# A change to a kernel

A Trainium2 kernel in raw Bass. Each change is traced through the code before it is run; then its result is given, and at the end why.

## The inputs

From the reference program:

~~~python
D_MODEL = 1024
BATCH = 1
SEQ = 1024
DEPTH = 1
DEC_BATCH = 1
DEC_SEQ = 64
PAST_LEN = 256
CHUNK = 64
HEAD_DIM = 64
N_FOX_HEADS = 8
N_SWA_HEADS = 8
N_SWA_KV = 2
SWA_GROUP = N_SWA_HEADS // N_SWA_KV
WINDOW = 128
WIN_CHUNKS = WINDOW // CHUNK
Q_BLOCK = 128
FOX_W = N_FOX_HEADS * HEAD_DIM
SWA_QW = N_SWA_HEADS * HEAD_DIM
SWA_KVW = N_SWA_KV * HEAD_DIM
MIX_W = FOX_W + SWA_QW
PROJ_W = 3 * FOX_W + N_FOX_HEADS + SWA_QW + 2 * SWA_KVW
N_GROUPS = 4
EXPERTS_PER_GROUP = 8
N_EXPERTS = N_GROUPS * EXPERTS_PER_GROUP
TOP_K = 2
D_EXPERT = 128
FORGET_BIAS = 4.0
EPS = 1e-6
SCALE = HEAD_DIM ** -0.5
F32 = jnp.float32
kernel_name = 'hybrid_fox_swa_hmoe_stream_step'
_drawn_inputs = setup_inputs
def setup_inputs(seed: int = 0) -> dict:
    key = jax.random.key(seed)
    ks = jax.random.split(key, 24)
    nrm = jax.random.normal
    L = DEPTH
    return {
        'x_prompt': nrm(ks[0], (BATCH, SEQ, D_MODEL), F32),
        'x_sample': nrm(ks[1], (DEC_BATCH, DEC_SEQ, D_MODEL), F32),
        'cache_fox_k': nrm(ks[2], (L, DEC_BATCH, PAST_LEN, N_FOX_HEADS, HEAD_DIM), F32),
        'cache_fox_v': nrm(ks[3], (L, DEC_BATCH, PAST_LEN, N_FOX_HEADS, HEAD_DIM), F32),
        'cache_fox_logf': jax.nn.log_sigmoid(FORGET_BIAS + nrm(ks[4], (L, DEC_BATCH, PAST_LEN, N_FOX_HEADS), F32)),
        'cache_swa_k': nrm(ks[5], (L, DEC_BATCH, WINDOW, N_SWA_KV, HEAD_DIM), F32),
        'cache_swa_v': nrm(ks[6], (L, DEC_BATCH, WINDOW, N_SWA_KV, HEAD_DIM), F32),
        'g_mix_norm': 1.0 + 0.02 * nrm(ks[7], (L, D_MODEL), F32),
        'w_in': nrm(ks[8], (L, D_MODEL, PROJ_W), F32) * D_MODEL ** -0.5,
        'b_forget': FORGET_BIAS + 0.1 * nrm(ks[9], (L, N_FOX_HEADS), F32),
        'swa_sinks': 0.5 * nrm(ks[10], (L, N_SWA_HEADS), F32),
        'g_fox_out': 1.0 + 0.02 * nrm(ks[11], (L, FOX_W), F32),
        'g_swa_out': 1.0 + 0.02 * nrm(ks[12], (L, SWA_QW), F32),
        'w_out': nrm(ks[13], (L, MIX_W, D_MODEL), F32) * MIX_W ** -0.5,
        'g_ffn_norm': 1.0 + 0.02 * nrm(ks[14], (L, D_MODEL), F32),
        'w_router_group': nrm(ks[15], (L, D_MODEL, N_GROUPS), F32) * D_MODEL ** -0.5,
        'b_router_group': 0.01 * nrm(ks[16], (L, N_GROUPS), F32),
        'w_router_expert': nrm(ks[17], (L, D_MODEL, N_EXPERTS), F32) * D_MODEL ** -0.5,
        'b_router_expert': 0.01 * nrm(ks[18], (L, N_EXPERTS), F32),
        'w_gate': nrm(ks[19], (L, N_EXPERTS, D_MODEL, D_EXPERT), F32) * D_MODEL ** -0.5,
        'w_up': nrm(ks[20], (L, N_EXPERTS, D_MODEL, D_EXPERT), F32) * D_MODEL ** -0.5,
        'w_down': nrm(ks[21], (L, N_EXPERTS, D_EXPERT, D_MODEL), F32) * D_EXPERT ** -0.5,
        'g_final': 1.0 + 0.02 * nrm(ks[22], (D_MODEL,), F32),
    }
def setup_inputs(seed=0):
    import zlib
    import numpy as np
    out = dict(_drawn_inputs(seed))
    spreads = {}
    factors = {'g_fox_out': 2.974,
     'b_router_group': 24.112,
     'b_router_expert': 5.239,
     'g_final': 7.943,
     'g_swa_out': 6.109,
     'g_ffn_norm': 4.204}
    for name, (base, spread) in spreads.items():
        noise = np.random.default_rng([zlib.crc32(name.encode()), seed]).standard_normal(out[name].shape)
        drawn = base * np.exp(spread * noise) if base else spread * noise
        out[name] = jnp.asarray(drawn.astype(out[name].dtype))
    for name, factor in factors.items():
        out[name] = (out[name] * factor).astype(out[name].dtype)
    return out
~~~

## The kernel

This version passes the check below. Parts that the changes do not touch are left out, as marked.

~~~python
from contextlib import ExitStack
import concourse.bass as bass
import numpy as np
from concourse import mybir
F32 = mybir.dt.float32
F32R = mybir.dt.float32r
BF16 = mybir.dt.bfloat16
I32 = mybir.dt.int32
ALU = mybir.AluOpType
ACT = mybir.ActivationFunctionType
AX = mybir.AxisListType
P = 128
# ... lines 13 to 20 left out
NH = 8
# ... lines 22 to 32 left out
BIG = 1.0e30
# ... lines 34 to 39 left out
def build(nc, t):
    ctx = ExitStack()
    with ctx:
        def sb(name, shape, dt=F32):
            return ctx.enter_context(nc.sbuf_tensor(name, shape, dt))
        def sem(name):
            return ctx.enter_context(nc.semaphore(name))
# ... lines 47 to 74 left out
        sqT = [cut(big, at + u * NT * P, NT * P) for u in range(2)]
        at += 2 * NT * P
        sprob = [cut(big, at + u * 4 * P, 2, 2 * P) for u in range(2)]
# ... lines 78 to 166 left out
        identb, causal, before, onesb = (cb[:, n * P:(n + 1) * P] for n in range(4))
# ... lines 168 to 185 left out
        nm = sb("nm", [P, 16])
        rs = sb("rs", [P, 16])
# ... lines 188 to 190 left out
        over = sb("over", [1, NOVER + 1], I32)
        ps = [ctx.enter_context(nc.psum_tensor(f"ps{b}", [P, 1024], F32)) for b in range(4)]
        bank = [ps[b // 2][:, 512 * (b % 2):512 * (b % 2) + 512] for b in range(8)]
        h_dram = nc.dram_tensor("h_rows", (TOK, D), F32, kind="Internal").ap()
        y_dram = nc.dram_tensor("y_rows", (2 * TOK, D), F32, kind="Internal").ap()
        id_dram = nc.dram_tensor("id_rows", (P * NTILES, 2), I32, kind="Internal").ap()
        names = """const_in gain_in small_in wf_in cache_in kv_out w_out_in g_late_in eps_set
            square_done rms_done rstd_done xn_done xT_done xh_done xl_done wg_hi_set wg_lo_set proj_done evac_v evac_s
            lf_v lf_s c_mm c_ready wo_hi_set wo_lo_set
            pad_set aug_set kv_staged st_T st_copied_s st_copied_v qk_done nmax_done exp_done pT_a pT_b cp_a cp_b pv_done o_done recip
            s_aug s_staged s_kT s_kcp s_qT_T s_qT_cp s_qk s_nm s_nmc s_exp s_sexp s_pT s_cpv s_cps s_pv s_rc s_od
            o_stat o_rms o_rstd on_done oT_done oTh_done oTl_done om_done x2_done h_stat h_rms h_rstd h_done h_out_a h_out_b hT_done hT_copied r_done
            r_step r_exp r_mask r_mm r_id id_init id_out id_in
            pool_went idx_set dst_set g_done gT_done gT_cs gT_cv gu_done e_done ev_step hid_done hidT_done hidT_cp dn_done y_cs y_cv hg_set
            v_idx v_g v_w v_gT v_gTc v_gu v_e v_s v_hid v_hT v_hTc v_dn v_y v_out experts_done
            f_acc f_stat f_rms f_rstd f_fin f_out_a f_out_b""".split()
        s = {n: sem(n) for n in names}
        wg_in = [sem(f"wg_in{u}") for u in range(2)]
        x_in = [sem(f"x_in{u}") for u in range(2)]
        xr_in = [sem(f"xr_in{u}") for u in range(2)]
        w_in_slot = [sem(f"w_in_slot{k}") for k in range(NSLOT)]
        g_in = [sem(f"g_in{u}") for u in range(4)]
        y_out = [sem(f"y_out{u}") for u in range(2)]
        y_in = [sem(f"y_in{u}") for u in range(2)]
        x_rows = t["x_prompt"].rearrange("a s d -> (a s) d")
        xs_rows = t["x_sample"].rearrange("a s d -> (a s) d")
        w_in_dram = t["w_in"].rearrange("l (p c) n -> p (l c) n", c=C)
        def wg_cols(g):
            at_ = g * WG + (NH if g >= FOX_G else 0)
            return w_in_dram[:, :, at_:at_ + WG]
        def wg_dest(g, i):
            to, c0 = (fox_t, g * WG) if g < FOX_G else (swa_t, (g - FOX_G) * WG)
            return to[:, i, c0:c0 + WG]
        def row(ap, n):
            return ap.rearrange("(a n) -> a n", a=1).broadcast_to([P, n])
        EVAC_V, EVAC_S = 3 + (NG * NT + 1) // 2, 3 + NG * NT // 2
        STEPS = [(u, i) for u in range(2) for i in range(NT)]
        NS = len(STEPS)
        nblk = [i + 1 for i in range(NP_T)] + [1 + PAST // P]
        TWO = [i for i in range(NT) if nblk[i] > 4]
# ... lines 231 to 237 stand in the diff
        def skeytile(i, b):
            return i - 1 + b if i < SAMPLE else [NT, SAMPLE][b]
        block = ctx.enter_context(nc.Block())
        @block.sync
        def _(sp):
            sp.dma_start(x[0], x_rows[0:P, :]).then_inc(x_in[0], 16)
            sp.dma_start(g0[:, :], row(t["g_mix_norm"].rearrange("l d -> (l d)"), D)).then_inc(s["gain_in"], 16)
            sp.dma_start(cf[:, :], t["const_f"]).then_inc(s["const_in"], 16)
            sp.dma_start(wg_raw[0], wg_cols(0)).then_inc(wg_in[0], 16)
            sp.dma_start(wf_raw, w_in_dram[:, :, QKV:QKV + NH]).then_inc(s["wf_in"], 16)
            sp.dma_start(x[1], x_rows[P:2 * P, :]).then_inc(x_in[1], 16)
            small_loads = [
                (cb[:, :], t["const_b"]), (ci[:, :], t["const_i"]), (cr[:, :], t["const_r"]),
                (bf[:, :], row(t["b_forget"].rearrange("l d -> (l d)"), NH)),
                (sraw[:, :], row(t["swa_sinks"].rearrange("l d -> (l d)"), NH)),
                (br[:, 0:GRP], row(t["b_router_group"].rearrange("l d -> (l d)"), GRP)),
                (br[:, GRP:GRP + NE], row(t["b_router_expert"].rearrange("l d -> (l d)"), NE)),
                (wr_t[:, :, 0:GRP], t["w_router_group"].rearrange("l (p c) n -> p (l c) n", c=C)),
                (wr_t[:, :, GRP:GRP + NE], t["w_router_expert"].rearrange("l (p c) n -> p (l c) n", c=C)),
                (lf_t[:, NT:NK, :], t["cache_fox_logf"].rearrange("l b (t p) h -> p (l b t) h", p=P)),
                (g1[:, 0:512], row(t["g_fox_out"].rearrange("l d -> (l d)"), 512)),
                (g1[:, 512:D], row(t["g_swa_out"].rearrange("l d -> (l d)"), 512)),
            ]
            for dst, src in small_loads:
                sp.dma_start(dst, src).then_inc(s["small_in"], 16)
            with sp.Fori(1, NP_T // 2) as j:
                for u in range(2):
                    sp.wait_ge(s["xn_done"], j * 2 + (u - 1))
                    sp.dma_start(x[u], x_rows[ds(j * 2 * P + u * P, P), :]).then_inc(x_in[u], 16)
            sp.wait_ge(s["xn_done"], NT - 2)
            sp.dma_start(x[0][0:DEC, :], xs_rows).then_inc(x_in[0], 16)
            sp.wait_ge(s["xn_done"], NT)
            for g in range(1, NG):
                if g >= 2:
                    sp.wait_ge(s["proj_done"], NT * (g - 1))
                sp.dma_start(wg_raw[g % 2], wg_cols(g)).then_inc(wg_in[g % 2], 16)
            sp.wait_ge(s["evac_v"], EVAC_V)
            sp.wait_ge(s["evac_s"], EVAC_S)
            sp.dma_start(ck[:, :, 0:NH * DH], t["cache_fox_k"].rearrange("l b (t p) h d -> p (l b t) (h d)", p=P)).then_inc(s["cache_in"], 16)
            sp.dma_start(cv[:, :, :], t["cache_fox_v"].rearrange("l b (t p) h d -> p (l b t) (h d)", p=P)).then_inc(s["cache_in"], 16)
# ... lines 278 to 481 left out
        def _(act):
# ... lines 483 to 486 left out
            def norm(i, j, u):
# ... lines 488 to 492 left out
                act.activation(st[:, 2 + u:3 + u], st[:, u:u + 1], ACT.Sqrt, bias=eps[:, 0:1], scale=1.0 / D).then_inc(s["rms_done"], 1)
# ... lines 494 to 539 left out
            act.activation(lz[:, n:2 * n], lz[:, 2 * n:3 * n], ACT.Exp, scale=-1.0).then_inc(s["lf_s"], 1)
            act.wait_ge(s["lf_s"], 1)
            act.activation(lz[:, 2 * n:3 * n], lz[:, n:2 * n], ACT.Ln, bias=eps[:, 1:2]).then_inc(s["lf_s"], 1)
            def stage_q(h6, u, gi):
                _, a, b = SG[gi]
                act.wait_ge(s["st_T"], h6 + (gi + 1))
                act.activation(qT[u][0:DH + 1, a * P:b * P], bank[7][0:DH + 1, 0:(b - a) * P], ACT.Copy, scale=SCALE).then_inc(s["st_copied_s"], 1)
            act.wait_ge(s["aug_set"], 4)
            for gi in range(3):
                stage_q(0, 0, gi)
            def fexp(it, k):
                u, i = STEPS[k]
                n = nblk[i] * P
                act.wait_ge(s["nmax_done"], it * NS + (k + 1))
                if k >= 1:
                    act.wait_ge(s["pT_a"], it * NS + max(k - 1, 1))
                act.activation(prob[k % 2][:, 0:n], ps[k % 2][:, 0:n], ACT.Exp, bias=nm[:, k % 2:k % 2 + 1],
                               accum_out=rs[:, k % 4:k % 4 + 1]).then_inc(s["exp_done"], 1)
            def copy_b(it, k):
                u, i = STEPS[k]
                n = nblk[i] * P
                if n > 512:
                    seen = sum(nblk[STEPS[m][1]] > 4 for m in range(k + 1))
                    act.wait_ge(s["pT_b"], it * 2 * len(TWO) + seen)
                    act.wait_ge(s["pv_done"], it * NS + (k - 1))
                    act.activation(probT[k % 2][:, 512:n], bank[5][:, 0:n - 512], ACT.Copy).then_inc(s["cp_b"], 1)
            with act.Fori(0, NH // 2) as it:
                fexp(it, 0)
                for k in range(NS):
                    u, i = STEPS[k]
                    if k + 1 < NS:
                        fexp(it, k + 1)
                    if i in SG_AT and SG_AT[i] < 3:
                        stage_q(it * 12 + 6 * (u + 1), 1 - u, SG_AT[i])
                    copy_b(it, k)
            def stage_sq(g3, u, gi):
                a, b = SSG[gi]
                act.wait_ge(s["s_qT_T"], g3 + (gi + 1))
                act.activation(sqT[u][:, a * P:b * P], bank[7][:, 0:(b - a) * P], ACT.Copy, scale=SCALE).then_inc(s["s_qT_cp"], 1)
            for gi in range(3):
                stage_sq(0, 0, gi)
            def sexp(it, k):
                u, i = STEPS[k]
                lo = P if i == 0 else 0
# ... lines 584 to 594 stand in the diff
                    act.wait_ge(s["s_pT"], it * NS + (k + 1))
                    if k > 1:
                        act.wait_ge(s["s_pv"], it * NS + (k - 1))
                    act.activation(sprobT[1][:, 0:n], bank[5][:, 0:n], ACT.Copy).then_inc(s["s_cps"], 1)
            with act.Fori(0, 2) as it:
                sexp(it, 0)
                for k in range(NS):
                    u, i = STEPS[k]
                    if k + 1 < NS:
                        sexp(it, k + 1)
                    if i in SSG_AT:
                        stage_sq(it * 6 + 3 * (u + 1), 1 - u, SSG_AT[i])
                    scopy(it, k)
                    if k in WO_AT:
                        act.wait_ge(s["w_out_in"], 16)
                        c = it * (C // 2) + WO_AT.index(k)
                        act.activation(w_out_h[:, ds(c, 1), :].rearrange("p a n -> p (a n)"), fox[:, ds(c * D + w_out_at, D)],
                                       ACT.Copy).then_inc(s["wo_hi_set"], 1)
            act.wait_ge(s["s_od"], 2 * NS + 1)
            def norm_o(i, u):
                if not (isinstance(i, int) and i < 2):
                    act.wait_ge(s["oT_done"], i * 2 - 2)
                for v in range(2):
                    act.activation(on[u][:, 512 * v:512 * v + 512], o_all[:, ds(i, 1), 512 * v:512 * v + 512].rearrange("p a n -> p (a n)"),
                                   ACT.Square, accum_out=st[:, 2 * u + v:2 * u + v + 1]).then_inc(s["o_stat"], 1)
                act.wait_ge(s["o_stat"], i * 2 + 2)
                act.activation(st[:, 4 + 2 * u:6 + 2 * u], st[:, 2 * u:2 * u + 2], ACT.Sqrt, bias=eps[:, 0:1], scale=2.0 / D).then_inc(s["o_rms"], 1)
            def high_o(i, u):
                if not (isinstance(i, int) and i < 2):
                    act.wait_ge(s["om_done"], i - 1)
                for b in range(2):
                    act.wait_ge(s["oT_done"], i * 2 + (b + 1))
                    act.activation(oTh[u][:, 4 * b:4 * b + 4, :], bank[b].rearrange("p (c k) -> p c k", c=4), ACT.Copy).then_inc(s["oTh_done"], 1)
            def norm_h(i, u):
                act.wait_ge(s["x2_done"], i * 2 + 2)
                if not (isinstance(i, int) and i < 2):
                    act.wait_ge(s["hT_done"], i * 2 - 2)
                    act.wait_ge(s["h_out_b" if u else "h_out_a"], (i - u) * 8)
                act.activation(hh[u], o_all[:, ds(i, 1), :].rearrange("p a n -> p (a n)"), ACT.Square,
                               accum_out=st[:, 12:13]).then_inc(s["h_stat"], 1)
                act.wait_ge(s["h_stat"], i + 1)
                act.activation(st[:, 13:14], st[:, 12:13], ACT.Sqrt, bias=eps[:, 0:1], scale=1.0 / D).then_inc(s["h_rms"], 1)
# ... lines 637 to 660 left out
            act.activation(rt["eqg"], rt["lg"], ACT.Exp).then_inc(s["r_exp"], 1)
            act.wait_ge(s["r_exp"], 3)
            act.activation(small["e21"], small["m2"], ACT.Exp).then_inc(s["r_exp"], 1)
            def copy_gT(tt, u):
                act.wait_ge(s["gT_done"], tt * 2 + 1)
                if not (isinstance(tt, int) and tt < 2):
                    act.wait_ge(s["gu_done"], tt - 1)
                act.activation(hgT[u][:, 0:4, :], bank[0].rearrange("p (c k) -> p c k", c=4), ACT.Copy).then_inc(s["gT_cs"], 1)
            def gate_exp(tt, u):
# ... lines 670 to 672 left out
                act.activation(ex["e"][u], bank[2 + u][:, 0:FE], ACT.Exp, scale=-1.0).then_inc(s["e_done"], 1)
# ... lines 674 to 683 left out
            def estep(tt, u, last=2):
                if last >= 1:
                    gate_exp(tt + 1, 1 - u)
                copy_hid(tt, u)
                if last >= 2:
                    copy_gT(tt + 2, u)
                copy_y(tt, u)
            copy_gT(0, 0)
            copy_gT(1, 1)
# ... lines 693 to 701 left out
            with act.Fori(0, NOVER) as k:
                with act.If(k < n_over):
# ... lines 704 to 706 left out
                    act.activation(ex["e"][0], bank[2][:, 0:FE], ACT.Exp, scale=-1.0).then_inc(s["v_e"], 1)
# ... lines 708 to 712 left out
            def norm_f(i, u, rows):
# ... lines 714 to 719 left out
                act.activation(st[0:rows, 2 + u:3 + u], st[0:rows, u:u + 1], ACT.Sqrt, bias=eps[0:rows, 0:1], scale=1.0 / D).then_inc(s["f_rms"], 1)
# ... lines 721 to 727 left out
        def _(dve):
# ... lines 729 to 733 left out
            dve.sem_inc(s["s_od"], 1)
# ... lines 735 to 814 left out
                dve.wait_ge(s["st_T"], h6 + (gi + 1))
                dve.tensor_copy(kT[u][0:DH + 1, a * P:b * P], bank[7][0:DH + 1, 0:(b - a) * P]).then_inc(s["st_copied_v"], 1)
            for gi in range(3, 6):
                stage_k(0, 0, gi)
            def fmax(it, k):
                n = nblk[STEPS[k][1]] * P
                dve.wait_ge(s["qk_done"], it * NS + (k + 1))
                dve.tensor_reduce(nm[:, k % 2:k % 2 + 1], ps[k % 2][:, 0:n], AX.X, ALU.max, negate=True).then_inc(s["nmax_done"], 1)
            def copy_a(it, k):
                n = min(nblk[STEPS[k][1]] * P, 512)
                dve.wait_ge(s["pT_a"], it * NS + (k + 1))
                dve.tensor_copy(probT[k % 2][:, 0:n], bank[4][:, 0:n]).then_inc(s["cp_a"], 1)
            def fnorm(it, k):
                u, i = STEPS[k]
                dve.reciprocal(rc[:, k % 2:k % 2 + 1], rs[:, k % 4:k % 4 + 1]).then_inc(s["recip"], 1)
                dve.wait_ge(s["recip"], it * NS + (k + 1))
                dve.wait_ge(s["pv_done"], it * NS + (k + 1))
                dve.tensor_scalar(o_all[:, i, ds(it * 2 * DH + u * DH, DH)], bank[6][:, (k % 2) * DH:(k % 2) * DH + DH],
                                  rc[:, k % 2:k % 2 + 1], None, ALU.mult).then_inc(s["o_done"], 1)
            with dve.Fori(0, NH // 2) as it:
                fmax(it, 0)
                for k in range(NS):
                    u, i = STEPS[k]
                    if k + 1 < NS:
                        fmax(it, k + 1)
                    if i in SG_AT and SG_AT[i] >= 3:
                        stage_k(it * 12 + 6 * (u + 1), 1 - u, SG_AT[i])
                    copy_a(it, k)
                    if k >= 1:
                        fnorm(it, k - 1)
                fnorm(it, NS - 1)
            pairs = sraw[:, :].rearrange("p (v g) -> p g v", v=2)
            dve.tensor_copy(sink[:, :].rearrange("p (g v) -> p g v", v=2), pairs)
            dve.tensor_scalar(nsink[:, :].rearrange("p (g v) -> p g v", v=2), pairs, -1.0, None, ALU.mult).then_inc(s["s_aug"], 1)
            dve.wait_ge(s["s_aug"], 1)
            dve.memset(skT[0][DH:P, :], 0.0).then_inc(s["s_aug"], 1)
            dve.memset(skT[1][0:DH, :], 0.0).then_inc(s["s_aug"], 1)
            for gi, (a, b) in enumerate([(0, 4), (4, 8), (8, 10)]):
                dve.wait_ge(s["s_kT"], gi + 1)
                dve.tensor_copy(skT[0][0:DH, a * P:b * P], bank[4 + gi % 2][0:DH, 0:(b - a) * P])
                dve.tensor_copy(skT[1][DH:P, a * P:b * P], bank[4 + gi % 2][DH:P, 0:(b - a) * P]).then_inc(s["s_kcp"], 1)
# ... lines 856 to 867 stand in the diff
                dve.tensor_tensor(nm[:, a:a + 2], nm[:, 12:14], nsink[:, ds(g2, 2)], ALU.min).then_inc(s["s_nmc"], 1)
                dve.wait_ge(s["s_nmc"], n + 2)
                dve.tensor_tensor(nm[:, q:q + 2], nm[:, a:a + 2], sink[:, ds(g2, 2)], ALU.add).then_inc(s["s_nm"], 1)
            def scopy(it, k):
                if k % 2 == 0:
                    n = 2 * P if STEPS[k][1] == 0 else 4 * P
                    dve.wait_ge(s["s_pT"], it * NS + (k + 1))
                    dve.tensor_copy(sprobT[0][:, 0:n], bank[4][:, 0:n]).then_inc(s["s_cpv"], 1)
            def snorm(it, k):
                u, i = STEPS[k]
                a, q = 4 + 2 * (k % 3), 10 + 2 * (k % 3)
                n = it * NS * 2 + 2 * k
                dve.wait_ge(s["s_sexp"], it * NS + (k + 1))
                dve.tensor_tensor(rc[:, 2:4], rs[:, a:a + 2], rs[:, q:q + 2], ALU.add).then_inc(s["s_rc"], 1)
                dve.wait_ge(s["s_rc"], n + 1)
                dve.reciprocal(rc[:, 4:6], rc[:, 2:4]).then_inc(s["s_rc"], 1)
                dve.wait_ge(s["s_rc"], n + 2)
                dve.wait_ge(s["s_pv"], it * NS + (k + 1))
                o = o_all[:, i, :].rearrange("p (b g d) -> p b g d", g=4, d=DH)[:, 2:4, ds(it * 2 + u, 1), :]
                dve.tensor_tensor(o.rearrange("p b g d -> p b (g d)"),
                                  bank[6][:, (k % 2) * P:(k % 2) * P + P].rearrange("p (v d) -> p v d", v=2),
# ... lines 889 to 897 stand in the diff
                    if k in WO_AT:
                        c = it * (C // 2) + WO_AT.index(k)
                        dve.wait_ge(s["wo_hi_set"], c + 1)
                        dve.tensor_tensor(w_out_l[:, ds(c, 1), :].rearrange("p a n -> p (a n)"), fox[:, ds(c * D + w_out_at, D)],
                                          w_out_h[:, ds(c, 1), :].rearrange("p a n -> p (a n)").bitcast(F32),
                                          ALU.subtract).then_inc(s["wo_lo_set"], 1)
                snorm(it, NS - 1)
            dve.wait_ge(s["s_od"], 2 * NS + 1)
            def scale_o(i, u):
                dve.wait_ge(s["o_rms"], i + 1)
                dve.reciprocal(st[:, 8 + 2 * u:10 + 2 * u], st[:, 4 + 2 * u:6 + 2 * u]).then_inc(s["o_rstd"], 1)
                dve.wait_ge(s["o_rstd"], i + 1)
                for v in range(2):
                    cols = slice(512 * v, 512 * v + 512)
                    dve.scalar_tensor_tensor(out=on[u][:, cols], in0=o_all[:, ds(i, 1), cols].rearrange("p a n -> p (a n)"),
                                             scalar=st[:, 8 + 2 * u + v:9 + 2 * u + v], in1=g1[:, cols],
                                             op0=ALU.mult, op1=ALU.mult).then_inc(s["on_done"], 1)
            def add_x(i, j, u):
                dve.wait_ge(xr_in[u], j * 16 + 16)
                dve.wait_ge(s["om_done"], i + 1)
                dve.wait_ge(s["on_done"], i * 2 + 2)
                for v in range(2):
                    cols = slice(512 * v, 512 * v + 512)
                    dve.tensor_tensor(o_all[:, ds(i, 1), cols].rearrange("p a n -> p (a n)"), bank[2 + 2 * u + v], xr[u][:, cols],
                                      ALU.add).then_inc(s["x2_done"], 1)
            def scale_h(i, u):
                dve.wait_ge(s["h_rms"], i + 1)
                dve.reciprocal(st[:, 14:15], st[:, 13:14]).then_inc(s["h_rstd"], 1)
                dve.wait_ge(s["h_rstd"], i + 1)
                dve.scalar_tensor_tensor(out=hh[u], in0=o_all[:, ds(i, 1), :].rearrange("p a n -> p (a n)"),
                                         scalar=st[:, 14:15], in1=g0[:, :], op0=ALU.mult, op1=ALU.mult).then_inc(s["h_done"], 1)
            def low_o(i, u):
                if not (isinstance(i, int) and i < 2):
                    dve.wait_ge(s["om_done"], i - 1)
                for b in range(2):
                    dve.wait_ge(s["oTh_done"], i * 2 + (b + 1))
                    dve.tensor_tensor(oTl[u][:, 4 * b:4 * b + 4, :], bank[b].rearrange("p (c k) -> p c k", c=4),
                                      oTh[u][:, 4 * b:4 * b + 4, :].bitcast(F32), ALU.subtract).then_inc(s["oTl_done"], 1)
            for i in range(3):
                scale_o(i, i % 2)
# ... lines 938 to 1014 left out
            link(dve.tensor_copy(rt["q"].rearrange("p t e -> p (t e)"), qi))
            link(dve.tensor_scalar(rt["tmp"], rt["rank"], float(NTILES), None, ALU.mult))
            link(dve.scalar_tensor_tensor(out=rt["tmp"], in0=rt["q"], scalar=float(1 - P * NTILES), in1=rt["tmp"],
                                          op0=ALU.mult, op1=ALU.add))
            link(dve.tensor_tensor(rt["pos"], rt["tmp"], iota[:, None, :].to_broadcast([P, NT, NE]), ALU.add))
            link(dve.tensor_scalar(rt["q"], rt["q"], 1.0, None, ALU.min))
            link(dve.tensor_tensor(rt["tmp"], rt["q"], nov[:, 5, None, :].to_broadcast([P, NT, NE]), ALU.mult))
            link(dve.tensor_tensor(rt["pos"], rt["pos"], rt["tmp"], ALU.add))
            link(dve.tensor_scalar(small["m0"], valid, float(-SKIP), float(SKIP), ALU.mult, ALU.add))
            for c, oh in enumerate(("oh1", "oh2")):
                link(dve.tensor_tensor(rt[oh], rt[oh], rt["pos"], ALU.mult))
                link(dve.tensor_reduce(small["p1"], rt[oh], AX.X, ALU.add))
                link(dve.tensor_tensor(dest[:, :].rearrange("p (t c) -> p t c", c=2)[:, :, c], small["p1"], small["m0"], ALU.add))
            dve.sem_inc(s["r_mask"], 1)
            link(dve.tensor_tensor(ovc, incl[:, None, :].to_broadcast([P, NOVER, NE]),
                                   iota[:, 0:NOVER, None].to_broadcast([P, NOVER, NE]), ALU.is_le))
            link(dve.tensor_reduce(ovf, ovc, AX.X, ALU.add))
            link(dve.tensor_scalar(ovf, ovf, float(NE - 1), None, ALU.min))
            link(dve.tensor_copy(over[0:1, 1:NOVER + 1], ovf[0:1, :]))
            link(dve.tensor_copy(over[0:1, 0:1], incl[0:1, NE - 1:NE]))
            dve.sem_inc(s["r_mask"], 1)
            def copy_gT(tt, u):
                dve.wait_ge(s["gT_done"], tt * 2 + 2)
                if not (isinstance(tt, int) and tt < 2):
                    dve.wait_ge(s["gu_done"], tt - 1)
                dve.tensor_copy(hgT[u][:, 4:8, :], bank[1].rearrange("p (c k) -> p c k", c=4)).then_inc(s["gT_cv"], 1)
            def gate(tt, u):
                dve.wait_ge(s["e_done"], tt + 1)
                dve.tensor_scalar(ex["s"][u], ex["e"][u], 1.0, None, ALU.add).then_inc(s["ev_step"], 1)
                dve.wait_ge(s["ev_step"], tt * 3 + 1)
                dve.reciprocal(ex["r"][u], ex["s"][u]).then_inc(s["ev_step"], 1)
                dve.wait_ge(s["ev_step"], tt * 3 + 2)
                dve.tensor_tensor(ex["a"][u], ex["r"][u], bank[2 + u][:, 0:FE], ALU.mult).then_inc(s["ev_step"], 1)
                dve.wait_ge(s["ev_step"], tt * 3 + 3)
                dve.tensor_tensor(ex["hid"][u], ex["a"][u], bank[2 + u][:, FE:2 * FE], ALU.mult).then_inc(s["hid_done"], 1)
            def copy_y(tt, u):
                dve.wait_ge(s["dn_done"], tt + 1)
                if not (isinstance(tt, int) and tt < 2):
                    dve.wait_ge(y_out[u], (tt - u) * 8)
                dve.tensor_copy(yo[u][:, 512:D], bank[5]).then_inc(s["y_cv"], 1)
            copy_gT(0, 0)
# ... lines 1056 to 1065 stand in the diff
            with dve.Fori(1, NE // 2 - 1) as j:
                for u in range(2):
                    estep(j * 2 + u, u)
            estep(NE - 2, 0, 1)
            estep(NE - 1, 1, 0)
            n_over = dve.value_load(over[0:1, 0:1], min_val=0, max_val=NOVER)
            with dve.Fori(0, NOVER) as k:
                with dve.If(k < n_over):
                    dve.wait_ge(s["v_gT"], k * 2 + 2)
                    dve.tensor_copy(hgT[0][:, 4:8, :], bank[1].rearrange("p (c k) -> p c k", c=4)).then_inc(s["v_gTc"], 1)
                    dve.wait_ge(s["v_e"], k + 1)
                    dve.tensor_scalar(ex["s"][0], ex["e"][0], 1.0, None, ALU.add).then_inc(s["v_s"], 1)
                    dve.wait_ge(s["v_s"], k * 3 + 1)
                    dve.reciprocal(ex["r"][0], ex["s"][0]).then_inc(s["v_s"], 1)
                    dve.wait_ge(s["v_s"], k * 3 + 2)
                    dve.tensor_tensor(ex["a"][0], ex["r"][0], bank[2][:, 0:FE], ALU.mult).then_inc(s["v_s"], 1)
                    dve.wait_ge(s["v_s"], k * 3 + 3)
                    dve.tensor_tensor(ex["hid"][0], ex["a"][0], bank[2][:, FE:2 * FE], ALU.mult).then_inc(s["v_hid"], 1)
                    dve.wait_ge(s["v_dn"], k + 2)
                    dve.tensor_copy(yo[0][:, 512:D], bank[5]).then_inc(s["v_y"], 1)
            def add_y(i, j, u, rows):
                dve.wait_ge(y_in[u], j * 32 + 32)
                o = o_all[0:rows, ds(i, 1), :].rearrange("p a n -> p (a n)")
                dve.scalar_tensor_tensor(out=o, in0=ya[u][0:rows, :], scalar=wgt[0:rows, ds(i, 1)], in1=o,
                                         op0=ALU.mult, op1=ALU.add).then_inc(s["f_acc"], 1)
                dve.wait_ge(s["f_acc"], i * 2 + 1)
                dve.scalar_tensor_tensor(out=o, in0=yb[u][0:rows, :], scalar=wgt[0:rows, ds(i + NT, 1)], in1=o,
                                         op0=ALU.mult, op1=ALU.add).then_inc(s["f_acc"], 1)
            def scale_f(i, u, rows):
                dve.wait_ge(s["f_rms"], i + 1)
                dve.reciprocal(st[0:rows, 4 + u:5 + u], st[0:rows, 2 + u:3 + u]).then_inc(s["f_rstd"], 1)
                dve.wait_ge(s["f_rstd"], i + 1)
                dve.scalar_tensor_tensor(out=fin[u][0:rows, :], in0=o_all[0:rows, ds(i, 1), :].rearrange("p a n -> p (a n)"),
                                         scalar=st[0:rows, 4 + u:5 + u], in1=g1[0:rows, :],
                                         op0=ALU.mult, op1=ALU.mult).then_inc(s["f_fin"], 1)
            dve.wait_ge(s["g_late_in"], 32)
            add_y(0, 0, 0, P)
            with dve.Fori(0, NP_T // 2 - 1) as j:
                add_y(j * 2 + 1, j, 1, P)
                scale_f(j * 2, 0, P)
                add_y(j * 2 + 2, j + 1, 0, P)
# ... lines 1107 to 1113 left out
        def _(pe):
# ... lines 1115 to 1173 left out
            def fqk(it, k):
# ... lines 1175 to 1187 left out
                for at_, k0, w in spans:
                    pe.matmul(ps[k % 2][:, at_:at_ + w], q, kT[u][:, k0:k0 + w], start=(at_ % 512 == 0), stop=False,
                              skip_group_check=True)
                pe.matmul(ps[k % 2][:, dg:dg + P], identb, causal, start=False, stop=True,
# ... lines 1192 to 1218 left out
                        v = fox_t[:, m, ds(it * 2 * DH + (2 * NH * DH + u * DH), DH)]
                    else:
                        v = cv[:, m - NT, ds(it * 2 * DH + u * DH, DH)]
                    mm = pe.matmul(bank[6][:, (k % 2) * DH:(k % 2) * DH + DH], probT[k % 2][:, b * P:(b + 1) * P], v,
                                   start=(b == 0), stop=(b == nb - 1))
                mm.then_inc(s["pv_done"], 1)
            with pe.Fori(0, NH // 2) as it:
                fqk(it, 0)
                for k in range(NS):
                    u, i = STEPS[k]
                    if k + 1 < NS:
                        fqk(it, k + 1)
                    if i in SG_AT:
                        stage(it * 2 + (u + 2), None, it * 6 + 3 * (u + 1), SG_AT[i])
                    ftrans(it, k)
                    if k >= 1:
                        fpv(it, k - 1)
                fpv(it, NS - 1)
            pe.wait_ge(s["o_done"], 4 * NS + 1)
            for gi, (a, b) in enumerate([(0, 4), (4, 8), (8, 10)]):
                if gi == 2:
                    pe.wait_ge(s["s_kcp"], 1)
                for m in range(a, b):
                    src = swa_t[:, m, NH * DH:NH * DH + 2 * DH] if m < NT else skv[:, 0:2 * DH]
                    mm = pe.transpose(bank[4 + gi % 2][:, (m - a) * P:(m - a + 1) * P], src, ident)
                mm.then_inc(s["s_kT"], 1)
            def s_stage(g1_, c3, gi):
                a, b = SSG[gi]
                if gi == 0:
                    pe.wait_ge(s["s_staged"], g1_)
                if not (isinstance(c3, int) and c3 + gi == 0):
                    pe.wait_ge(s["s_qT_cp"], c3 + gi)
                for m in range(a, b):
                    mm = pe.transpose(bank[7][:, (m - a) * P:(m - a + 1) * P], sqst[:, m, :], ident)
                mm.then_inc(s["s_qT_T"], 1)
            for gi in range(3):
                s_stage(1, 0, gi)
            pe.wait_ge(s["s_kcp"], 3)
            pe.wait_ge(s["s_aug"], 3)
            def sqk(it, k):
# ... lines 1259 to 1275 stand in the diff
                pe.wait_ge(s["s_exp"], it * NS * 2 + 2 * (k + 1))
                if k >= 2:
                    pe.wait_ge(s["s_cps"] if k % 2 else s["s_cpv"], it * (NS // 2) + k // 2)
                n = 0
                for v in range(2):
                    for b in range(1 if i == 0 else 0, 2):
                        mm = pe.transpose(bank[4 + k % 2][:, n * P:(n + 1) * P], sprob[k % 2][:, v, b * P:(b + 1) * P], ident)
                        n += 1
                mm.then_inc(s["s_pT"], 1)
            def spv(it, k):
                u, i = STEPS[k]
                if k % 2 == 0:
                    pe.wait_ge(s["s_cpv"], it * (NS // 2) + (k // 2 + 1))
                else:
                    pe.wait_ge(s["s_cps"], it * (NS // 2) + (k // 2 + 1))
                pe.wait_ge(s["s_od"], it * NS + (k + 1))
                n = 0
                for v in range(2):
                    for b in range(1 if i == 0 else 0, 2):
                        m = skeytile(i, b)
                        val = swa_t[:, m, NH * DH + (2 + v) * DH:NH * DH + (3 + v) * DH] if m < NT else skv[:, (2 + v) * DH:(3 + v) * DH]
                        mm = pe.matmul(bank[6][:, (k % 2) * P + v * DH:(k % 2) * P + (v + 1) * DH],
                                       sprobT[k % 2][:, n * P:(n + 1) * P], val,
                                       start=(b == (1 if i == 0 else 0)), stop=(b == 1))
                        n += 1
# ... lines 1301 to 1310 stand in the diff
                    if k >= 1:
                        spv(it, k - 1)
                spv(it, NS - 1)
            def transpose_o(i, u):
                pe.wait_ge(s["on_done"], i * 2 + 2)
                if not isinstance(i, int) or i >= 3:
                    pe.wait_ge(s["hT_copied"], i * 2 - 4)
                elif i > 0:
                    pe.wait_ge(s["oTl_done"], i * 2)
                for c in range(C):
                    mm = pe.transpose(bank[c // 4][:, (c % 4) * P:(c % 4) * P + P], on[u][:, c * P:(c + 1) * P], ident)
                    if c % 4 == 3:
                        mm.then_inc(s["oT_done"], 1)
            def out_proj(i, u):
                pe.wait_ge(s["oTl_done"], i * 2 + 2)
                if not (isinstance(i, int) and i < 2):
                    pe.wait_ge(s["x2_done"], i * 2 - 2)
                for n in range(2):
                    mm = three_passes(bank[2 + 2 * u + n], (lambda c: oTh[u][:, c, :], lambda c: oTl[u][:, c, :]),
                                      (lambda c: w_out_h[:, c, 512 * n:512 * n + 512], lambda c: w_out_l[:, c, 512 * n:512 * n + 512]))
                mm.then_inc(s["om_done"], 1)
            def transpose_h(i, u, last):
                pe.wait_ge(s["h_done"], i + 1)
                pe.wait_ge(s["oTl_done"], last * 2 + 2)
                if not (isinstance(i, int) and i < 1):
                    pe.wait_ge(s["hT_copied"], i * 2)
                src = hh[u].rearrange("p (k c) -> p c k", c=C)
                for c in range(C):
                    mm = pe.transpose(bank[c // 4][:, (c % 4) * P:(c % 4) * P + P], src[:, c, :], ident)
                    if c % 4 == 3:
                        mm.then_inc(s["hT_done"], 1)
            def router(i):
                pe.wait_ge(s["hT_copied"], i * 2 + 2)
                for c in range(C):
                    mm = pe.matmul(bank[6][:, ds(i * (GRP + NE), GRP + NE)], hhT[:, c, :], wr_t[:, c, :],
                                   start=(c == 0), stop=(c == C - 1))
                mm.then_inc(s["r_done"], 1)
            def ostep(i, u, more=True):
                if not (isinstance(i, int) and i == NT - 1):
                    out_proj(i + 1, 1 - u)
                if not (isinstance(i, int) and i == 0):
# ... lines 1352 to 1355 left out
            pe.wait_ge(s["s_od"], 2 * NS + 1)
# ... lines 1357 to 1416 left out
            def estep(tt, j4, k, last=2):
                if last >= 1:
                    gu(tt + 1, j4 + (k + 1) // NSLOT, (k + 1) % NSLOT)
                hd(tt, k)
                if last >= 2:
# ... lines 1422 to 1456 left out
def constants():
# ... lines 1458 to 1465 left out
    bias = np.where(seen[:, None, :], -slope[None, :, None] * dist[:, None, :], -BIG)
    bias = bias.reshape(P, 2, 4, 2 * P).transpose(0, 2, 1, 3).reshape(P, 2 * NH * P)
    const_b = np.concatenate([np.eye(P), causal, r[:, None] < r[None, :], np.ones((P, P)), bias], axis=1).astype(mybir.dt.np(BF16))
# ... lines 1469 to 1488 left out
~~~

## The check

Each version is built for the chip and then run in the instruction-level simulator with its race detector on. The run must end, and the outputs must be finite and agree with the reference within bounds. A version can fail by a data race, a semaphore race, a deadlock, NaN or inf, wrong values, a read of memory that it has not written, or a refusal by the build. The simulator fills memory that was never written with NaN and refuses most reads of bytes that still belong to an earlier tile.

## Change 1, to the kernel above

~~~diff
--- before.py
+++ after.py
@@ -231,7 +231,7 @@
         SG = [("q", 0, 4), ("q", 4, 8), ("q", 8, 9), ("k", 0, 4), ("k", 4, 8), ("k", 8, 11)]
         SG_AT = {2: 0, 3: 1, 4: 2, 5: 3, 6: 4, 7: 5}
         SSG = [(0, 4), (4, 8), (8, 9)]
-        SSG_AT = {3: 0, 5: 1, 7: 2}
+        SSG_AT = {2: 0, 4: 1, 6: 2}
         WO_AT = (4, 8, 12, 16)
         def keytile(i, b):
             return b if i < SAMPLE else [NT, NT + 1, SAMPLE][b]
@@ -584,11 +584,13 @@
                 act.wait_ge(s["s_nm"], it * NS + (k + 1))
                 if k >= 1:
                     act.wait_ge(s["s_pT"], it * NS + max(k - 1, 1))
+                if k >= 3:
+                    act.wait_ge(s["s_od"], it * NS + (k - 1))
                 for v in range(2):
-                    act.activation(sprob[k % 2][:, v, lo:2 * P], ps[k % 2][:, v * 256 + lo:v * 256 + 256], ACT.Exp,
-                                   bias=nm[:, 4 + 2 * (k % 2) + v:5 + 2 * (k % 2) + v],
+                    act.activation(sprob[k % 2][:, v, lo:2 * P], bank[k % 3][:, v * 256 + lo:v * 256 + 256], ACT.Exp,
+                                   bias=nm[:, 2 * (k % 3) + v:1 + 2 * (k % 3) + v],
                                    accum_out=rs[:, 4 + 2 * (k % 3) + v:5 + 2 * (k % 3) + v]).then_inc(s["s_exp"], 1)
-                act.activation(rs[:, 10 + 2 * (k % 3):12 + 2 * (k % 3)], nm[:, 8 + 2 * (k % 2):10 + 2 * (k % 2)], ACT.Exp).then_inc(s["s_sexp"], 1)
+                act.activation(rs[:, 10 + 2 * (k % 3):12 + 2 * (k % 3)], nm[:, 6 + 2 * (k % 3):8 + 2 * (k % 3)], ACT.Exp).then_inc(s["s_sexp"], 1)
             def scopy(it, k):
                 if k % 2:
                     n = 2 * P if STEPS[k][1] == 0 else 4 * P
@@ -856,12 +858,12 @@
             def smax(it, k):
                 u, i = STEPS[k]
                 lo = P if i == 0 else 0
-                a, q = 4 + 2 * (k % 2), 8 + 2 * (k % 2)
+                a, q = 2 * (k % 3), 6 + 2 * (k % 3)
                 n = it * NS * 2 + 2 * k
                 dve.wait_ge(s["s_qk"], it * NS + (k + 1))
-                if k >= 2:
-                    dve.wait_ge(s["s_sexp"], it * NS + (k - 1))
-                dve.tensor_reduce(nm[:, 12:14], ps[k % 2][:, 0:512].rearrange("p (v n) -> p v n", v=2)[:, :, lo:256],
+                if k >= 3:
+                    dve.wait_ge(s["s_sexp"], it * NS + (k - 2))
+                dve.tensor_reduce(nm[:, 12:14], bank[k % 3].rearrange("p (v n) -> p v n", v=2)[:, :, lo:256],
                                   AX.X, ALU.max, negate=True).then_inc(s["s_nmc"], 1)
                 dve.wait_ge(s["s_nmc"], n + 1)
                 g2 = it * 4 + 2 * u
@@ -889,9 +891,10 @@
                                   rc[:, 4:6, None].to_broadcast([P, 2, DH]), ALU.mult).then_inc(s["s_od"], 1)
             with dve.Fori(0, 2) as it:
                 smax(it, 0)
+                smax(it, 1)
                 for k in range(NS):
-                    if k + 1 < NS:
-                        smax(it, k + 1)
+                    if k + 2 < NS:
+                        smax(it, k + 2)
                     scopy(it, k)
                     if k >= 1:
                         snorm(it, k - 1)
@@ -1056,10 +1059,10 @@
             copy_gT(1, 1)
             gate(0, 0)
             def estep(tt, u, last=2):
+                if last >= 2:
+                    copy_gT(tt + 2, u)
                 if last >= 1:
                     gate(tt + 1, 1 - u)
-                if last >= 2:
-                    copy_gT(tt + 2, u)
                 copy_y(tt, u)
             estep(0, 0)
             estep(1, 1)
@@ -1259,17 +1262,17 @@
                 u, i = STEPS[k]
                 if i == 0:
                     pe.wait_ge(s["s_qT_cp"], it * 6 + 3 * (u + 1))
-                if k >= 2:
-                    pe.wait_ge(s["s_exp"], it * NS * 2 + 2 * (k - 1))
+                if k >= 3:
+                    pe.wait_ge(s["s_exp"], it * NS * 2 + 2 * (k - 2))
                 for v in range(2):
                     for b in range(1 if i == 0 else 0, 2):
                         m = skeytile(i, b)
-                        pe.matmul(ps[k % 2][:, v * 256 + b * P:v * 256 + (b + 1) * P], sqT[u][:, i * P:(i + 1) * P],
+                        pe.matmul(bank[k % 3][:, v * 256 + b * P:v * 256 + (b + 1) * P], sqT[u][:, i * P:(i + 1) * P],
                                   skT[v][:, m * P:(m + 1) * P], start=(v == 0 and b == (1 if i == 0 else 0)), stop=False,
                                   skip_group_check=True)
                 lo = P if i == 0 else 0
                 bias = alibi[:, ds(it * 4 * 256 + u * 2 * 256, 512)].rearrange("p (v n) -> p v n", v=2)[:, :, lo:256]
-                pe.matmul(ps[k % 2][:, 0:512].rearrange("p (v n) -> p v n", v=2)[:, :, lo:256], identb, bias,
+                pe.matmul(bank[k % 3].rearrange("p (v n) -> p v n", v=2)[:, :, lo:256], identb, bias,
                           start=False, stop=True, skip_group_check=True).then_inc(s["s_qk"], 1)
             def strans(it, k):
                 u, i = STEPS[k]
@@ -1301,10 +1304,11 @@
                 mm.then_inc(s["s_pv"], 1)
             with pe.Fori(0, 2) as it:
                 sqk(it, 0)
+                sqk(it, 1)
                 for k in range(NS):
                     u, i = STEPS[k]
-                    if k + 1 < NS:
-                        sqk(it, k + 1)
+                    if k + 2 < NS:
+                        sqk(it, k + 2)
                     if i in SSG_AT:
                         s_stage(it * 2 + (u + 2), it * 6 + 3 * (u + 1), SSG_AT[i])
                     strans(it, k)
~~~

### Trace

1. The hunks in order.
 - `SSG_AT` goes from {3,5,7} to {2,4,6}: the steps at which PE transposes `sqst` into bank 7 and ACT copies it to `sqT[1-u]`.
 - ACT `sexp`: scores come from `bank[k % 3]`, biases from `nm` columns 0..5, sink terms from columns 6..11, and a wait on `s_od` is added for k>=3.
 - DVE `smax`: same columns and banks; its `s_sexp` wait moves to k>=3 and k-2.
 - DVE loop: `smax` runs two steps ahead.
 - DVE expert `estep`: `copy_gT(tt + 2)` now precedes `gate(tt + 1)`.
 - PE `sqk`: banks 0, 1, 2, with `s_exp` for k>=3 and k-2.
 - PE loop: `sqk` runs two steps ahead.

2. Shapes and counts. SEQ 1024 gives 8 prompt tiles plus one sample tile, so NT=9, NS=18, `SAMPLE`=8, and k=9 is u=1, i=0. `bank[0]` and `bank[1]` are the halves of `ps[0]`; `bank[2]` is the first half of `ps[1]`. `nm` is [P, 16]: a = 0,2,4, q = 6,8,10, scratch 12:14, so nothing overlaps. The bias slice `2 * (k % 3) + v:1 + 2 * (k % 3) + v` is one column wide and lies in a. The sink slice 6+2(k%3) equals q. `rs` stays at 4..9 and 10..15. `bank[k % 3].rearrange(...)` has the 512 columns that the old slice had.

3. Bank 1 is newly used here. Does anything else hold it? Transposes use banks 4 and 5, the value product 6, staging 7. Forgetting attention used all of `ps[0]`, but PE waits `s["o_done"], 4 * NS + 1` before this phase. Each `o_done` follows `pv_done`, which follows the exps. Afterwards `transpose_o` takes banks 0 and 1 behind `s["s_od"], 2 * NS + 1`, which follows every score read. Bank 1 is free throughout.

4. Score bank reuse inside the loop. `sqk(3)` writes bank 0 after `s_exp >= 2`: both exps of k=0 are done, and each of them followed `s_nm`, so the reduce is done too. For k=10 the wait is 16, the exps of 0..7, and k=7 is the last user of bank 1. For k=17 it is 30, k=0..14, and 14 shares bank 2. At it=1 the first three have no wait, and their predecessors are 15, 16, 17. PE has by then issued `strans(0,17)`, which waited `s_exp >= 36`. At any moment PE on k+2, DVE on k+1 and ACT on k have distinct banks, so no collision arises.

5. Accumulation bits. The first matmul of a step has `start=True`; the Trainium skill's PSUM page says this clears the bits of the whole bank on the written quadrants. The remaining blocks overwrite, and the bias matmul adds over the same columns. For i=0 only columns 128:256 and 384:512 are written and read. With three steps in three separate banks, no start clears another open group.

6. `nm` reuse. `smax(k)` waits `s_sexp >= it*NS + k-2`, which means steps 0..k-3. For k=3 that is 1, for k=17 it is 15. The sink exp that increments `s_sexp` follows both score exps in ACT's strict FIFO. For it=1, k=0..2, DVE has passed `snorm(0,17)`, which waited `s_sexp >= 18`. In it=0, columns 0:2 held the biases of `fexp`; DVE passed `pv_done` for the last of those steps in `fnorm`, so they are read. Scratch 12:14 is protected by `s_nmc` waits n+1 and n+2, and `smax` is still issued in order 0,1,2,..., so the counts fit.

7. `rs` reuse with the deeper lookahead. `smax(k)` now stands in loop k-2, behind only `snorm(k-4)`, so `s_nm` no longer shows that `snorm(k-3)` has read its slot. Is that covered? The new wait is `s_od >= it*NS + k-1`. `dve.sem_inc(s["s_od"], 1)` puts one in ahead, so after `snorm(j)` the value is it*NS + j + 2; equality gives j=k-3. For k=3 the value is 2, `snorm(0)`. For it=1, k=2 no wait is needed: `smax(1,0)` comes after `snorm(0,17)`. Only DVE increments `s_od`, its one `sem_inc` ahead of all the compute increments, so the wait is unambiguous.

8. Could that wait close a cycle? `sexp(k+1)` stands in ACT's loop k and needs `snorm(k-2)`, in DVE loop k-1. Ahead of it there are `smax(k+1)` and `scopy(k-1)`. `smax(k+1)` needs `sqk(k+1)`, in PE loop k-1, which needs the exps of k-2. `snorm(k-2)` needs `spv(k-2)`, PE loop k-1, behind `strans(k-1)`, which needs the exps of k-1; ACT issued those in loop k-2. `spv(k-2)` needs the copy of k-2 and `snorm(k-3)`. All of these precede ACT's loop k. First trip: `sexp(1)` waits `s_pT >= 1`, from `strans(0)` in PE loop 0, behind `sqk(2)` without a bank wait. `sexp(3)` waits `snorm(0)`, DVE loop 1. No cycle.

9. Staging. `sqk(9)` is now issued in PE loop 7 and waits `s_qT_cp >= it*6 + 6`. With the old map the last group would be staged in loop 7 after it. With the new map PE stages groups in loops 2, 4, 6, and ACT copies the last in its loop 6 after `sexp(7)`, which needs `snorm(4)` from DVE loop 5. So the wait is met. `sqk(1,0)` waits 9, supplied at k=15 of it=0.

10. Is `sqT[1-u]` overwritten too early? At k=11 ACT writes `sqT[0]`, last read by `sqk(8)`; ACT has just passed `sexp(12)`, which implies `s_qk` 13. At k=2 of it=1 it writes `sqT[1]`, last read by `sqk(0,17)`, also behind. Bank 7 is ordered by `s_qT_cp >= c3 + gi`. The staging producer's lines are left out; the printed reader keeps `s_staged` at the same value.

11. The other buffers of this phase. `sprob[k % 2]` keeps `s_pT`: k=5 waits 4, `strans(3)`. At it=1, k=0, ACT has passed `scopy(0,17)`, which waited `s_pT >= 18`. `sprobT` and banks 4, 5, 6 keep their own waits, none of which counted on the lookahead.

12. Expert reorder: can `copy_gT(tt+2)` block something that needs `gate(tt+1)`? It waits `gT_done >= 2*tt+6` and `gu_done >= tt+1`. PE `estep(tt)` runs `gu(tt+1)`, `hd(tt)`, then the branch for last>=2, whose body is left out. `hd(tt)` consumes `gate(tt)`, issued in DVE's earlier step (`gate(0,0)` ahead of the first). ACT's `gate_exp(tt+1)` stands before its `copy_hid(tt)`, and uses the output of `gu(tt+1)`, whose operand copy is from DVE step tt-1. Nothing printed waits for `gate(tt+1)` on the way. At tt=0, `copy_gT(2)` needs 6 and 1, both reached with `gate(0)` finished.

13. Data in that reorder: `hgT[u]` is still protected by `gu_done`. The gate of tt+1 uses bank 3-u and slots 1-u, while the copy uses bank 1. Rewriting `ex["hid"][1-u]` still depends on `e_done`, which ACT issues after `copy_hid(tt-1)`. `ev_step` and `gT_cv` keep their counts.

14. Weighing. No fault stands. The riskiest access is the rewrite of `rs` slots in `sexp`, since the lookahead removed the old ordering; `act.wait_ge(s["s_od"], it * NS + (k - 1))` closes it exactly at `snorm(k-3)`. The staging shift is the other delicate point and fits `sqk(9)`. The left-out producer and expert lines leave a small doubt. The forecast is that the version passes.

Verdict before the run: it passes the check (chance of passing: 91 in 100).

### Result

The version passed the check.

## Why change 1 passed

A near version deadlocked:

~~~text
DeadlockException: Deadlock detected!
simulate(): machine quiescent with 6 timeline(s) still parked — deadlock:
  Core 0: ACT waits for PE, PE waits for ACT.
  The program has branches, so an instruction said to be still to come may never run.
  Core 0: ACT is stuck at I-1529 (Activation, kernel.py:578): s_qT_T (Sem147) is 5 and must be >= 6. PE I-5740 (Matmult, kernel.py:1255) adds 1 on each pass of its loop, and PE is stuck in that loop at I-5837; 5 more instructions would add to it.
[cut]
~~~

From that version to this one:

~~~diff
--- before.py
+++ after.py
@@ -232,5 +232,5 @@
         SG_AT = {2: 0, 3: 1, 4: 2, 5: 3, 6: 4, 7: 5}
         SSG = [(0, 4), (4, 8), (8, 9)]
-        SSG_AT = {3: 0, 5: 1, 7: 2}
+        SSG_AT = {2: 0, 4: 1, 6: 2}
         WO_AT = (4, 8, 12, 16)
         def keytile(i, b):
@@ -1060,8 +1060,8 @@
             gate(0, 0)
             def estep(tt, u, last=2):
+                if last >= 2:
+                    copy_gT(tt + 2, u)
                 if last >= 1:
                     gate(tt + 1, 1 - u)
-                if last >= 2:
-                    copy_gT(tt + 2, u)
                 copy_y(tt, u)
             estep(0, 0)
~~~

The two-step lookahead moves `sqk(9)` (u=1, i=0) into PE's loop pass k=7, ahead of that pass's `s_stage`. It waits `s["s_qT_cp"], it * 6 + 3 * (u + 1)`, which is 6 at it=0: all three groups of `sqT[1]` copied by ACT. `SSG_AT = {2: 0, 4: 1, 6: 2}` puts the last group in pass 6, so it is transposed and copied before PE depends on it.

The near version has the lookahead with `{3: 0, 5: 1, 7: 2}`. Three initial groups plus those of passes 3 and 5 make `s_qT_T` 5. In pass 7, PE parks in `sqk(9)` for the sixth copy, while ACT in `stage_sq` waits for the sixth transpose, which PE would issue only after `sqk(9)`. The message prints that: `s_qT_T (Sem147) is 5 and must be >= 6`, with ACT and PE waiting for each other. It does not print PE's own wait; `sqk(9)` is the likely one. The first kernel could keep the old map because its `sqk(9)` stood in pass 8.

The rule comes from the code: an in-order queue cannot reach a producer placed behind a wait that needs it. The expert reorder plays no part in that message.

The other risk, `rs` slots losing their ordering, is closed by `act.wait_ge(s["s_od"], it * NS + (k - 1))`, which names `snorm(k-3)`. A run without it: not run.

On a chip. No chip run of this version is shown, and a pass in the simulator leaves that open.

The trace in hindsight. Step 9 decided it: it places `sqk(9)` in PE loop 7 with a wait of 6 and says of the old map that "the last group would be staged in loop 7 after it", which is the near version's deadlock. Recounted: s_od reaches it*NS + j + 2 after `snorm(j)`, so step 7's j=k-3 holds, and step 9's 9 copies come at k=15. Steps 10 and 12 rested partly on left-out lines, the producer of `sqst` and the rest of PE's expert `estep`; the pass settles both doubts for the simulator.

To carry over. To carry over, the check for a longer lookahead: when a lookahead on one in-order engine grows by a step, recompute in which loop pass each prefetched instruction's wait now falls, and check that the staging which satisfies it through another engine is issued ahead of that wait in that same queue.
